# A change to a kernel

A Trainium2 kernel in Tile for eight cores. Each change is traced through the code before it is run; then its result is given, and at the end why.

## The inputs

From the reference program:

~~~python
D_MODEL = 1024
BATCH = 1
SEQ = 256
DEPTH = 2
N_HYB = (DEPTH + 1) // 2
N_REC = DEPTH // 2
NORM_EPS = 1e-6
CONV_K = 4
D_FF = 2816
D_SSM = D_MODEL
SSM_HEAD_DIM = 64
SSM_HEADS = D_SSM // SSM_HEAD_DIM
SSM_GROUPS = 2
SSM_STATE = 128
SSM_CONV_DIM = D_SSM + 2 * SSM_GROUPS * SSM_STATE
SSD_CHUNK = 128
FOX_HEAD_DIM = 128
FOX_HEADS = 8
D_FOX = FOX_HEADS * FOX_HEAD_DIM
Q_BLOCK = 128
HYB_IN = D_SSM + SSM_CONV_DIM + SSM_HEADS + 3 * D_FOX + FOX_HEADS
D_RNN = D_MODEL
RNN_BLOCKS = 8
RNN_BLOCK = D_RNN // RNN_BLOCKS
RG_LRU_C = 8.0
kernel_name = "hybrid_ssd_fox_rglru_macaron_sandwich"
~~~

The reference program's inputs, by name, type and shape, before any split over the cores:

~~~text
x: bfloat16 [1, 256, 1024]
norm_g: bfloat16 [2, 6, 1024]
ffn_w_in: bfloat16 [2, 2, 1024, 5632]
ffn_w_out: bfloat16 [2, 2, 2816, 1024]
hyb_w_in: bfloat16 [1, 1024, 5656]
ssm_conv_w: bfloat16 [1, 4, 1536]
ssm_conv_b: bfloat16 [1, 1536]
ssm_dt_bias: bfloat16 [1, 16]
ssm_a_log: bfloat16 [1, 16]
ssm_d: bfloat16 [1, 16]
ssm_norm_g: bfloat16 [1, 1024]
fox_b_f: bfloat16 [1, 8]
hyb_w_out: bfloat16 [1, 2048, 1024]
rec_w_in: bfloat16 [1, 1024, 2048]
rec_conv_w: bfloat16 [1, 4, 1024]
rec_conv_b: bfloat16 [1, 1024]
rec_w_a: bfloat16 [1, 8, 128, 128]
rec_b_a: bfloat16 [1, 1024]
rec_w_x: bfloat16 [1, 8, 128, 128]
rec_b_x: bfloat16 [1, 1024]
rec_lambda: bfloat16 [1, 1024]
rec_w_out: bfloat16 [1, 1024, 1024]
~~~

## The kernel

This version passes the check below. Parts that the changes do not touch are left out, as marked.

~~~python
import contextlib
import numpy as np
import concourse.bass as bass
from concourse import mybir
BF = mybir.dt.bfloat16
F32 = mybir.dt.float32
ALU = mybir.AluOpType
ACT = mybir.ActivationFunctionType
AX = mybir.AxisListType
ALL = ("core_a", "core_b", "hbm")
P = 128
NC = 8
NT = 128
TS = NT // NC
D = 1024
DC = 8
# ... lines 17 to 20 left out
def input_shard_spec():
    return {
# ... lines 23 to 32 left out
        "ssm_dt_bias": (None, ALL),
        "ssm_a_log": (None, ALL),
        "ssm_d": (None, ALL),
        "fox_b_f": (None, ALL),
    }
def kernel(tc, ins, outs):
    nc = tc.nc
    out = outs[0]
    import ml_dtypes
    idx = np.arange(P)
    cb = np.zeros((P, 128 + 128 + 128 + TS), np.float32)
    cb[:, 0:128] = np.eye(P)
# ... lines 45 to 60 stand in the diff
        tc.sbuf_pool(name="wk", bufs=2) as K,
        tc.psum_pool(name="ps", bufs=1) as PS,
# ... lines 63 to 71 stand in the diff
            return PS.tile([P, n], dt, name=tag, tag=tag, bufs=bufs)
        xtok = [st([P, D], BF, f"xtok{h}") for h in range(2)]
        cbt = st([P, 400], BF, "cbt")
        gst = st([96, P], BF, "gst")
        xown = st([2 * TS, D], BF, "xown")
        nc.sync.dma_start(out=xtok[0][:], in_=ins["x"][0, 0:P, :])
        nc.scalar.dma_start(out=cbt[:], in_=cb_d[:, :])
        nc.scalar.dma_start(out=xtok[1][:], in_=ins["x"][0, P:2 * P, :])
        nc.scalar.preload_act_table_set("natural_log_exp_and_others")
        pid_s = nc.sync.partition_id()
        nc.sync.dma_start(out=gst[:], in_=ins["norm_g"].rearrange("l j (c d) -> (l j c) d", d=P))
        ident = cbt[:, 0:128]
        ones = cbt[:, 128:256]
        maskU = cbt[:, 256:384]
        sel = cbt[:, 384:400]
# ... lines 87 to 89 left out
        def queue_load(dst, src, first):
            todo.append((dst, src, first))
        def load_now(n):
            for _ in range(n):
                dst, src, _f = todo.pop(0)()
                nc.sync.dma_start(out=dst, in_=src)
        def load_after(gate, n):
            for _ in range(n):
                dst, src, first = todo.pop(0)()
                nc.gpsimd.tensor_copy(out=first, in_=gate)
                nc.sync.dma_start(out=dst, in_=src)
        def queue_ffn(i):
# ... lines 102 to 104 left out
            def lin(g):
                if g == 0:
                    t = W.tile([P, DC, 2, FP], BF, name=f"win{i}", tag="win", bufs=2)
# ... lines 108 to 110 left out
                return t[:, :, g, 0:FF], src[:, :, bass.ds(pid_s * FF + g * 2816, FF)], t[0:1, 0, g, 0:1]
            def lout(k):
                if k == 0:
                    o = W.tile([P, 3, D], BF, name=f"wout{i}", tag="wout", bufs=2)
# ... lines 115 to 123 left out
        for h in range(2):
            nc.sync.dma_start(out=xown[h * TS:(h + 1) * TS, :], in_=ins["x"][0, bass.ds(pid_s * TS + h * P, TS), :])
        pid_g = nc.gpsimd.partition_id()
        grp = pid_s // 4
        grg = pid_g // 4
        pst = st([16, P], BF, "pst")
# ... lines 130 to 139 stand in the diff
            nc.gpsimd.dma_start(out=pst[12 + j:13 + j, :], in_=cbias[:, bass.ds(offs[j], P)])
        nc.gpsimd.dma_start(out=pst[15:16, :], in_=ins["ssm_norm_g"][:, :])
        nc.sync.dma_start(out=pstr[0:4, :], in_=ins["rec_conv_w"][0])
        for j, n in enumerate(("rec_conv_b", "rec_b_a", "rec_b_x", "rec_lambda")):
            nc.sync.dma_start(out=pstr[4 + j:5 + j, :], in_=ins[n][:, :])
# ... lines 145 to 156 stand in the diff
        nc.sync.dma_start(out=hwin[:, :, 1, :], in_=hw[:, :, bass.ds(grp * P + 2048, P)])
        nc.sync.dma_start(out=hwin[:, :, 2, :], in_=hw[:, :, bass.ds(grp * P + 2304, P)])
        wdf = W.tile([P, DC, 3], BF, name="wdf")
        nc.sync.dma_start(out=wdf[:, :, 0:2], in_=hw[:, :, bass.ds(pid_s * 2 + 2560, 2)])
        nc.sync.dma_start(out=wdf[:, :, 2:3], in_=hw[:, :, bass.ds(pid_s + 5648, 1)])
        hwout = W.tile([P, 2, D], BF, name="hwout")
        def simple(dst, src, first):
            todo.append(lambda: (dst, src, first))
        simple(hwin[:, :, 3, :], hw[:, :, bass.ds(pid_s * P, P)], hwin[0:1, 0, 3, 0:1])
        for j in range(3):
            simple(hwin[:, :, 4 + j, :], hw[:, :, bass.ds(pid_s * P + 2576 + 1024 * j, P)], hwin[0:1, 0, 4 + j, 0:1])
        for j in range(2):
            simple(hwout[:, j, :], ins["hyb_w_out"][0, bass.ds(pid_s * P + 1024 * j, P), :], hwout[0:1, j, 0:1])
        queue_ffn(1)
        queue_ffn(2)
        rwin = W.tile([P, DC, 2, P], BF, name="rwin")
        rsrc = ins["rec_w_in"][0].rearrange("(c p) f -> p c f", p=P)
        for j in range(2):
            simple(rwin[:, :, j, :], rsrc[:, :, bass.ds(pid_s * P + 1024 * j, P)], rwin[0:1, 0, j, 0:1])
        rwa = W.tile([P, 2, P], BF, name="rwa")
        simple(rwa[:, 0, :], ins["rec_w_a"][0, 0], rwa[0:1, 0, 0:1])
        simple(rwa[:, 1, :], ins["rec_w_x"][0, 0], rwa[0:1, 1, 0:1])
        rwout = W.tile([P, D], BF, name="rwout")
        simple(rwout[:], ins["rec_w_out"][0], rwout[0:1, 0:1])
        queue_ffn(3)
        release = {
            (0, "a", 0): 2, (0, "a", 1): 2, (0, "g", 0): 2,
            (1, "x", 0): 2, (1, "x", 1): 2,
            (1, "a", 0): 1, (1, "a", 1): 1, (1, "g", 0): 2, (1, "g", 1): 1,
            (2, "a", 0): 1, (2, "a", 1): 3,
# ... lines 187 to 198 stand in the diff
                s = cc.sems[sem_i[0]]
                sem_i[0] += 1
                inc = cc.remote_dma_broadcast_einops(dst, src, remote_sem=s, **pat)
                cc.wait_inc(s, inc, acquire=[dst])
            epsc = st([P, 1], F32, "epsc")
            nc.vector.memset(epsc[:], EPS)
            coef = [st([P, 3, TS], F32, f"coef{h}") for h in range(2)]
            for h in range(2):
                nc.vector.memset(coef[h][:, 0, :], 1.0)
            def sigmoid_neg_ln(dst, src, gc):
                nc.vector.tensor_scalar(out=gc, in0=src, scalar1=-43.0, scalar2=None, op0=ALU.max)
                nc.scalar.activation(out=dst, in_=gc, func=ACT.Exp, scale=-1.0)
                nc.scalar.activation(out=dst, in_=dst, func=ACT.Ln, bias=1.0)
                nc.scalar.activation(out=dst, in_=dst, func=ACT.Exp, scale=-1.0)
            def warm(gate, n):
                t = mm_t(tag="y", bufs=2)
                for _ in range(n):
                    nc.tensor.matmul(t[:], ones, gate, start=True, stop=True)
            gps = PS.tile([P, 96], BF, name="gps", tag="ss", bufs=1)
            nc.tensor.transpose(gps[:], gst[:], ident[0:96, 0:96])
            gT = st([P, 12, DC], F32, "gT")
            nc.vector.tensor_copy(out=gT[:], in_=gps[:].rearrange("p (n c) -> p n c", c=DC))
            for l in range(2):
                for j in (1, 5):
                    n = l * 6 + j
                    nc.vector.tensor_scalar(out=gT[:, n, :], in0=gT[:, n, :], scalar1=0.5, scalar2=None, op0=ALU.mult)
            def gb(l, j, n):
                return gT[:, l * 6 + j, :].unsqueeze(2).to_broadcast([P, DC, n])
# ... lines 227 to 233 stand in the diff
                else:
                    nc.vector.scalar_tensor_tensor(out=junk[:], in0=xtok[h][:], scalar=1.0, in1=xtok[h][:], op0=ALU.mult, op1=ALU.mult, accum_out=ssum[:])
                r = kt([P, 1], F32, "r0")
                nc.scalar.activation(out=r[:], in_=ssum[:], func=ACT.Ln, scale=1.0 / D, bias=epsc[:])
                nc.scalar.activation(out=r[:], in_=r[:], func=ACT.Exp, scale=-0.5)
                dr = kt([P, P], BF, "dr")
                nc.vector.tensor_scalar(out=dr[:], in0=ident, scalar1=r[:], scalar2=None, op0=ALU.mult)
                xt = st([P, DC, P], BF, f"xn0_{h}")
                xps = [mm_t() for _ in range(2)]
                for c in range(DC):
                    nc.tensor.matmul(xps[c // 4][:, (c % 4) * P:(c % 4 + 1) * P], xtok[h][:, c * P:(c + 1) * P], dr[:], start=True, stop=True)
                nc.vector.tensor_tensor(out=xt[:, 0:4, :], in0=xps[0][:].rearrange("p (c t) -> p c t", c=4),
                                        in1=gT[:, 0, 0:4].unsqueeze(2).to_broadcast([P, 4, P]), op=ALU.mult)
                for c in range(4, 8):
                    nc.scalar.activation(out=xt[:, c, :], in_=xps[1][:, (c - 4) * P:(c - 3) * P], func=ACT.Copy, scale=gT[:, 0, c:c + 1])
                xn0.append(xt)
# ... lines 250 to 252 left out
            def carry(h, x, gnext):
                xres[h] = x
                g1 = kt([P, DC, TS], F32, f"xg1_{h}")
                nc.gpsimd.tensor_tensor(out=g1[:], in0=x[:], in1=gb(*gnext, TS), op=ALU.mult)
                xg1[h] = g1
                k = kt([P, DC, 3, TS], BF, f"stk{h}")
                nc.gpsimd.tensor_tensor(out=k[:, :, 0, :], in0=x[:], in1=x[:], op=ALU.mult)
                stk[h] = k
            def own_setup():
                xop = PS.tile([P, DC, 2 * TS], BF, name="xop", tag="ss", bufs=1)
                for c in range(DC):
                    nc.tensor.transpose(xop[:, c, :], xown[:, c * P:(c + 1) * P], ident[0:2 * TS, 0:2 * TS])
                for h in range(2):
                    t = kt([P, DC, TS], F32, f"xres{h}", bufs=2)
                    nc.vector.tensor_copy(out=t[:], in_=xop[:, :, h * TS:(h + 1) * TS])
                    carry(h, t, (0, 2))
            def act_in(s, h):
                if s == 0:
                    return lambda c: xn0[h][:, c, :]
                t = agr[s - 1][h]
                return lambda c: t[:, :, c * TS:(c + 1) * TS]
            last_mm = [None]
            pin = []
            def send(s, h, ys):
                o = snd[s % 2][h]
# ... lines 278 to 284 stand in the diff
                w, wo = win[i], wout[i]
                hT = kt([P, 3, P], BF, "hT")
                pss, gss = [], []
                for m in range(3):
                    ps = mm_t()
                    pss.append(ps)
                    for c in range(DC):
                        nc.tensor.matmul(ps[:, 0:P], w[:, c, 0, m * P:(m + 1) * P], xin(c), start=(c == 0), stop=(c == DC - 1))
                    gc = kt([P, P], F32, "tm", bufs=3)
                    sg = kt([P, P], F32, "th", bufs=3)
                    sigmoid_neg_ln(sg[:], ps[:, 0:P], gc[:])
                    gs = kt([P, P], F32, "h1", bufs=3)
                    nc.gpsimd.tensor_tensor(out=gs[:], in0=gc[:], in1=sg[:], op=ALU.mult)
                    gss.append(gs)
                for m in range(3):
                    for c in range(DC):
                        nc.tensor.matmul(pss[m][:, P:2 * P], w[:, c, 1, m * P:(m + 1) * P], xin(c), start=(c == 0), stop=(c == DC - 1))
                    nc.vector.tensor_tensor(out=hT[:, m, :], in0=gss[m][:], in1=pss[m][:, P:2 * P], op=ALU.mult)
                ys = [mm_t(tag="y", bufs=2) for _ in range(2)]
                for m, n in ((0, 0), (1, 0), (0, 1), (1, 1), (2, 0), (2, 1)):
                    last_mm[0] = nc.tensor.matmul(ys[n][:], hT[:, m, :], wo[:, m, n * 512:(n + 1) * 512], start=(m == 0), stop=(m == 2))
                send(s, h, ys)
            last_act = [None]
            xbs = [None, None]
# ... lines 309 to 316 stand in the diff
                nc.vector.tensor_tensor(out=yg[:], in0=yr[:], in1=gb(*gpost, TS), op=ALU.mult)
                s1 = PS.tile([P, TS], F32, name="s1", tag="ss", bufs=1)
                for c in range(DC):
                    nc.tensor.matmul(s1[:], ones, sq[:, c, :], start=(c == 0), stop=(c == DC - 1))
                last = gnext is None
                x = xres[h]
                cf_ = coef[h]
                ln1 = kt([P, TS], F32, "ln1")
                nc.scalar.activation(out=ln1[:], in_=s1[:], func=ACT.Ln, scale=1.0 / D, bias=epsc[:])
                nc.scalar.activation(out=cf_[:, 1, :], in_=ln1[:], func=ACT.Exp, scale=-0.5)
                r1 = cf_[:, 1, :].unsqueeze(1).to_broadcast([P, DC, TS])
                if last:
                    t = kt([P, DC, TS], F32, "t1")
                    nc.vector.tensor_tensor(out=t[:], in0=yg[:], in1=r1, op=ALU.mult)
                    xn = kt([P, DC, TS], BF, "xfin")
                    nc.vector.tensor_tensor(out=xn[:], in0=t[:], in1=x[:], op=ALU.add)
# ... lines 333 to 339 stand in the diff
                    nc.sync.dma_start(out=out[0, h * P:(h + 1) * P, :], in_=fin[h][:])
                    return
                k = stk[h]
                nc.scalar.activation(out=cf_[:, 2, :], in_=ln1[:], func=ACT.Exp, scale=-1.0)
                nc.vector.scalar_tensor_tensor(out=k[:, :, 1, :], in0=yg[:], scalar=2.0, in1=x[:], op0=ALU.mult, op1=ALU.mult)
                nc.scalar.activation(out=k[:, :, 2, :], in_=yg[:], func=ACT.Square)
                y1 = kt([P, DC, TS], F32, "yy1")
                nc.vector.tensor_tensor(out=y1[:], in0=yg[:], in1=gb(*gnext, TS), op=ALU.mult)
                s2 = PS.tile([P, 3, TS], F32, name="s2", tag="ss2", bufs=1)
                for c in range(DC):
                    nc.tensor.matmul(s2[:].rearrange("p k t -> p (k t)"), ones, k[:, c, :, :].rearrange("p k t -> p (k t)"), start=(c == 0), stop=(c == DC - 1))
                q = kt([P, 3, TS], F32, "q")
                nc.vector.tensor_tensor(out=q[:], in0=s2[:], in1=cf_[:], op=ALU.mult)
                v2 = kt([P, TS], F32, "v2")
                nc.vector.tensor_reduce(out=v2[:], in_=q[:].rearrange("p k t -> p t k"), axis=AX.X, op=ALU.add)
                t1 = kt([P, DC, TS], F32, "t1")
                nc.vector.tensor_tensor(out=t1[:], in0=y1[:], in1=r1, op=ALU.mult)
                nc.vector.tensor_tensor(out=t1[:], in0=t1[:], in1=xg1[h][:], op=ALU.add)
                r2 = kt([P, TS], F32, "r2")
                nc.scalar.activation(out=r2[:], in_=v2[:], func=ACT.Ln, scale=1.0 / D, bias=epsc[:])
                last_act[0] = nc.scalar.activation(out=r2[:], in_=r2[:], func=ACT.Exp, scale=-0.5)
                xb = kt([P, DC, TS], BF, "xb")
                nc.vector.tensor_tensor(out=xb[:], in0=t1[:], in1=r2[:].unsqueeze(1).to_broadcast([P, DC, TS]), op=ALU.mult)
                exch(agr[s][h][:], xb[:].rearrange("p c t -> p (c t)"), repeat="R p f -> S p R f")
                load_after(xb[0:1, 0, 0:1], release.get((s, "g", h), 0))
                xbs[h] = xb
                t = kt([P, DC, TS], F32, "t2")
                nc.gpsimd.tensor_tensor(out=t[:], in0=yg[:], in1=r1, op=ALU.mult)
                xn = kt([P, DC, TS], F32, f"xres{h}", bufs=2)
                nc.gpsimd.tensor_tensor(out=xn[:], in0=t[:], in1=x[:], op=ALU.add)
                if gnn is not None:
                    carry(h, xn, gnn)
                else:
                    xres[h] = xn
            for h in range(2):
                ffn_pre(0, 0, h)
            with contextlib.ExitStack() as stack:
# ... lines 377 to 385 stand in the diff
                pT = st([P, 24], F32, "pT")
# ... lines 387 to 399 stand in the diff
                dgs = st([P, 15, P], BF, "dgs")
                for j in range(15):
                    nc.vector.tensor_scalar(out=dgs[:, j, :], in0=ident, scalar1=pT[:, j:j + 1], scalar2=None, op0=ALU.mult)
# ... lines 403 to 410 stand in the diff
                nc.vector.memset(rbuf[:, 0:3], 0.0)
# ... lines 412 to 511 stand in the diff
                    for j in range(2):
                        nc.tensor.matmul(py[:], Xp[b][:, j, :], m[:, j, :], start=(n == 0), stop=(n == 2 * len(Ms) - 1))
                        n += 1
                y1 = kt([P, P], F32, "y1")
# ... lines 516 to 538 stand in the diff
                nc.vector.tensor_reduce(out=mx[:], in_=lg[:, 0:nk], axis=AX.X, op=ALU.max, negate=True)
                pe = kt([P, 2 * P], F32, "pe")
                rs = kt([P, 1], F32, "rs")
                nc.scalar.activation(out=pe[:, 0:nk], in_=lg[:, 0:nk], func=ACT.Exp, bias=mx[:], accum_out=rs[:])
                ri = kt([P, 1], F32, "ri")
                nc.vector.reciprocal(out=ri[:], in_=rs[:])
                pn = kt([P, 2 * P], BF, "pn")
                nc.vector.tensor_scalar(out=pn[:, 0:nk], in0=pe[:, 0:nk], scalar1=ri[:], scalar2=None, op0=ALU.mult)
                pt = PS.tile([P, 2 * P], BF, name="pt", tag="y", bufs=2)
                for b in range(h + 1):
                    nc.tensor.transpose(pt[:, b * P:(b + 1) * P], pn[:, b * P:(b + 1) * P], ident)
                pts = kt([P, 2 * P], BF, "pts")
                nc.vector.tensor_copy(out=pts[:, 0:nk], in_=pt[:, 0:nk])
                po = PS.tile([P, P], F32, name="po", tag="y", bufs=2)
                for b in range(h + 1):
# ... lines 554 to 570 stand in the diff
            wT = st([P, 2, P], F32, "wT")
            def rec_pre1(s, h):
                xin = act_in(s, h)
                ps = mm_t()
                for j in (1, 0):
                    for c in range(DC):
                        nc.tensor.matmul(ps[:, j * P:(j + 1) * P], rwin[:, c, j, :], xin(c), start=(c == 0), stop=(c == DC - 1))
                t0 = h * P
                nc.vector.tensor_copy(out=rbuf[:, 3 + t0:3 + t0 + P], in_=ps[:, P:2 * P])
                pc = mm_t()
                for k in range(4):
                    nc.tensor.matmul(pc[:, 0:P], dgr[:, k, :], rbuf[:, t0 + k:t0 + k + P], start=(k == 0), stop=False)
                nc.tensor.matmul(pc[:, 0:P], dgr[:, 4, :], ones, start=False, stop=True)
                xc = kt([P, P], BF, "xc")
                nc.vector.tensor_copy(out=xc[:], in_=pc[:, 0:P])
                pg = mm_t()
                for j in range(2):
                    nc.tensor.matmul(pg[:, j * P:(j + 1) * P], rwa[:, j, :], xc[:], start=True, stop=True)
                th = kt([P, 2, P], F32, "thr")
                for j in range(2):
                    set0.append(nc.scalar.activation(out=th[:, j, :], in_=pg[:, j * P:(j + 1) * P], func=ACT.Tanh, scale=0.5, bias=ph[:, 21 + j:22 + j]))
                tt = kt([P, P], F32, "tta")
                set0.append(nc.scalar.activation(out=tt[:], in_=th[:, 0, :], func=ACT.Tanh, scale=cl5[:, 1:2], bias=cl5[:, 1:2]))
                a = kt([P, P], F32, "aa")
                set0.append(nc.scalar.activation(out=a[:], in_=th[:, 0, :], func=ACT.Exp, scale=cl5[:, 0:1], bias=cl5[:, 0:1]))
                d1 = kt([P, P], F32, "d1")
# ... lines 597 to 600 left out
                ix = kt([P, P], F32, "ix")
                nc.vector.scalar_tensor_tensor(out=ix[:], in0=th[:, 1, :], scalar=1.0, in1=pc[:, 0:P], op0=ALU.add, op1=ALU.mult)
                x2 = kt([P, P], F32, "x2")
                nc.scalar.activation(out=x2[:], in_=ps[:, 0:P], func=ACT.Square)
                nc.vector.tensor_scalar(out=x2[:], in0=x2[:], scalar1=0.044715, scalar2=1.0, op0=ALU.mult, op1=ALU.add)
                x3 = kt([P, P], F32, "x3")
                nc.vector.tensor_tensor(out=x3[:], in0=x2[:], in1=ps[:, 0:P], op=ALU.mult)
                tg = kt([P, P], F32, "tg")
                set0.append(nc.scalar.activation(out=tg[:], in_=x3[:], func=ACT.Tanh, scale=float(np.sqrt(2.0 / np.pi))))
                g2 = kt([P, P], F32, "g2")
                nc.vector.scalar_tensor_tensor(out=g2[:], in0=tg[:], scalar=1.0, in1=ps[:, 0:P], op0=ALU.add, op1=ALU.mult)
                recs[h] = (a, ix, g2)
            def rec_root():
                sw = kt([P, 2, P], F32, "sw")
# ... lines 615 to 617 left out
            def rec_pre2(s, h):
                a, ix, g2 = recs[h]
                uu = kt([P, P], F32, "uu")
                nc.vector.tensor_tensor(out=uu[:], in0=ix[:], in1=recs["sw"][:, h, :], op=ALU.mult)
                nc.vector.tensor_tensor_scan(out=hsc[h][:], data0=a[:], data1=uu[:], initial=(0.0 if h == 0 else hsc[0][:, P - 1:P]), op0=ALU.mult, op1=ALU.add)
                hr = kt([P, P], BF, "hr")
                nc.vector.scalar_tensor_tensor(out=hr[:], in0=hsc[h][:], scalar=0.5, in1=g2[:], op0=ALU.mult, op1=ALU.mult)
                ys = [mm_t(tag="y", bufs=2) for _ in range(2)]
# ... lines 626 to 662 left out
~~~

## The check

Each version is built for the chip and then run in the instruction-level simulator with its race detector on. The run must end, and the outputs must be finite and agree with the reference within bounds. A version can fail by a data race, a semaphore race, a deadlock, NaN or inf, wrong values, a read of memory that it has not written, or a refusal by the build. The simulator fills memory that was never written with NaN and refuses most reads of bytes that still belong to an earlier tile. Tile gives a tile its slot at its first write; tiles of one tag take their slots in the order in which the code first writes them, while other ready work may be reordered; a deadlock over slots is found when the kernel is built.

## Change 1, to the kernel above

~~~diff
--- before.py
+++ after.py
@@ -45,16 +45,19 @@
     cb[:, 128:256] = 1.0
     cb[:, 256:384] = (idx[None, :] >= idx[:, None])
     cb[:, 384:400] = (idx[:, None] % TS == np.arange(TS)[None, :])
-    cf = np.zeros((P, 128 + 384), np.float32)
+    cf = np.zeros((P, 128 + 128 + 3), np.float32)
     cf[:, 0:128] = np.where(idx[None, :] <= idx[:, None], 0.0, NEG)
-    cf[:, 128:512] = 1.0
-    cf[:, 128] = cf[:, 256] = cf[:, 384] = 0.0
-    gmn = np.zeros((2, NC, 128), np.float32)
-    gmn[0, 0:4] = 1.0
-    gmn[1, 4:8] = 1.0
+    cf[:, 128:256] = (idx[None, :] % TS == idx[:, None] % TS) & (idx[None, :] // 64 == idx[:, None] // 64)
+    cf[:, 256:259] = (1.0, 1.0, -1.0)
+    c3 = np.zeros((3, 516), np.float32)
+    for j in range(3):
+        c3[j, j * P:(j + 1) * P] = 1.0
+    c3[:, 384:387] = np.eye(3)
+    c3[:, 387] = (1.0, 1.0, -1.0)
+    c3[:, 388:516] = 1.0
     cb_d = nc.inline_tensor(cb.astype(ml_dtypes.bfloat16), name="const_bf")
     cf_d = nc.inline_tensor(cf, name="const_f32")
-    gm_d = nc.inline_tensor(gmn, name="const_gm")
+    c3_d = nc.inline_tensor(c3, name="const_3")
     with (
         tc.sbuf_pool(name="wts", bufs=1) as W,
         tc.sbuf_pool(name="per", bufs=1) as S,
@@ -63,9 +66,9 @@
     ):
         def st(shape, dt, name):
             return S.tile(shape, dt, name=name)
-        one_buf = {"junk", "u", "au", "dtb", "thc", "sgc", "L1", "M1", "seg", "kb", "bc", "jk", "vt"}
-        shared_tag = {"aa": "thz", "tta": "zz", "d1": "gmk", "ix": "rg", "uu": "y2", "thr": "L",
-                      "tg": "y1", "g2": "jk2", "hr": "ysm", "xc": "sqy", "sw": "lg", "tm": "tm", "dr": "sqy"}
+        one_buf = {"junk", "L1", "M1", "seg", "bc", "vt"}
+        shared_tag = {"aa": "zc", "tta": "zz", "d1": "gmk", "ix": "gcx", "uu": "y2", "thr": "L", "x2": "sgx", "x3": "y1",
+                      "hr": "ysm", "xc": "sqy", "sw": "lg", "dr": "sqy"}
         def kt(shape, dt, name, bufs=None):
             return K.tile(shape, dt, name=name, tag=shared_tag.get(name, name), bufs=1 if name in one_buf and name not in shared_tag else bufs)
         def mm_t(dt=F32, n=512, tag="mm", bufs=3):
@@ -130,10 +133,11 @@
         pstr = st([8, P], BF, "pstr")
         cw, cbias = ins["ssm_conv_w"], ins["ssm_conv_b"]
         offs = [pid_g * P, grg * P + 1024, grg * P + 1280]
-        hs = st([P, 5], BF, "hs")
-        nc.gpsimd.dma_start(out=hs[:, 0:2], in_=ins["ssm_dt_bias"][0].partition_broadcast(P))
-        nc.gpsimd.dma_start(out=hs[:, 2:3], in_=ins["fox_b_f"][0].partition_broadcast(P))
-        nc.gpsimd.dma_start(out=hs[:, 3:5], in_=ins["ssm_a_log"][0].partition_broadcast(P))
+        hs = st([P, 2], BF, "hs")
+        nc.gpsimd.dma_start(out=hs[:], in_=ins["ssm_a_log"][0].partition_broadcast(P))
+        bst = st([3, 1], BF, "bst")
+        nc.gpsimd.dma_start(out=bst[0:2, :], in_=ins["ssm_dt_bias"][0].rearrange("(a b) -> a b", b=1))
+        nc.gpsimd.dma_start(out=bst[2:3, :], in_=ins["fox_b_f"][0].rearrange("(a b) -> a b", b=1))
         for j in range(3):
             nc.gpsimd.dma_start(out=pst[4 * j:4 * j + 4, :], in_=cw[0, :, bass.ds(offs[j], P)])
         for j in range(3):
@@ -145,12 +149,12 @@
         dsk = st([P, 1], BF, "dsk")
         for j in range(2):
             nc.gpsimd.dma_start(out=dsk[64 * j:64 * j + 64, :], in_=ins["ssm_d"][0, j:j + 1].partition_broadcast(64))
-        cft = st([P, 512], F32, "cft")
+        cft = st([P, 259], F32, "cft")
         nc.sync.dma_start(out=cft[:], in_=cf_d[:, :])
         negm = cft[:, 0:128]
-        rmask = cft[:, 128:512]
-        gm = st([NC, P], F32, "gm")
-        nc.sync.dma_start(out=gm[:], in_=gm_d[bass.ds(grp, 1)].rearrange("g r p -> (g r) p"))
+        gmask = cft[:, 128:256]
+        c3t = st([3, 516], F32, "c3t")
+        nc.sync.dma_start(out=c3t[:], in_=c3_d[:, :])
         hw = ins["hyb_w_in"][0].rearrange("(c p) f -> p c f", p=P)
         hwin = W.tile([P, DC, 7, P], BF, name="hwin")
         nc.sync.dma_start(out=hwin[:, :, 0, :], in_=hw[:, :, bass.ds(pid_s * P + 1024, P)])
@@ -187,12 +191,12 @@
             (3, "a", 0): 1, (3, "a", 1): 1, (3, "g", 0): 2,
         }
         NS = 6
-        snd = [[st([P, D], BF, f"snd{s}_{h}") for h in range(2)] for s in range(2)]
-        rcv = [[st([P, D], BF, f"rcv{s}_{h}") for h in range(2)] for s in range(NS)]
+        snd = [[st([P, D + 2 * s], BF, f"snd{s}_{h}") for h in range(2)] for s in range(2)]
+        rcv = [[st([P, D + 2 if s == 1 else D], BF, f"rcv{s}_{h}") for h in range(2)] for s in range(NS)]
+        rcvF = [st([P, D], BF, f"rcvF{h}") for h in range(2)]
         agr = [[st([P, NC, P], BF, f"agr{s}_{h}") for h in range(2)] for s in range(NS - 1)]
         fin = [st([P, D], BF, f"fin{h}") for h in range(2)]
-        sqr = [st([NC, P], F32, f"sqr{h}") for h in range(2)]
-        shared = [t[:] for r in rcv for t in r] + [t[:] for r in agr for t in r] + [t[:] for t in fin] + [t[:] for t in sqr]
+        shared = [t[:] for r in rcv for t in r] + [t[:] for r in agr for t in r] + [t[:] for t in fin] + [t[:] for t in rcvF]
         with tc.collective(replica_groups=[list(range(8))], shared_outs=shared, sems=4 * NS + 2) as cc:
             sem_i = [0]
             def exch(dst, src, **pat):
@@ -227,7 +231,7 @@
             xn0 = []
             warm(cbt[:, 0:128].unsqueeze(1).to_broadcast([P, 4, P]), 6)
             for h in range(2):
-                junk = kt([P, D], BF, "junk")
+                junk = snd[0][h]
                 ssum = kt([P, 1], F32, "ssum")
                 if h == 0:
                     nc.scalar.activation(out=junk[:], in_=xtok[h][:], func=ACT.Square, accum_out=ssum[:])
@@ -278,7 +282,7 @@
                 e0 = nc.vector.tensor_copy(out=o[:, 0:512], in_=ys[0][:])
                 e1 = nc.scalar.copy(out=o[:, 512:1024], in_=ys[1][:])
                 pin[:] = [last_mm[0], e0, e1]
-                exch(rcv[s][h][:], o[:], rearrange="R (S a) f -> S (R a) f")
+                exch(rcv[s][h][:], o[:, 0:D], rearrange="R (S a) f -> S (R a) f")
                 load_after(o[0:1, 0:1], release.get((s, "a", h), 0))
             def ffn_pre(s, i, h):
                 xin = act_in(s, h)
@@ -309,8 +313,20 @@
             def post(s, h, gpost, gnext, gnn):
                 rc = rcv[s][h]
                 yr = PS.tile([P, DC, TS], F32, name="yr", tag="yr", bufs=1)
-                for c in range(DC):
-                    nc.tensor.matmul(yr[:, c, :], rc[:, c * P:(c + 1) * P], sel, start=True, stop=True)
+                if s == 1:
+                    pgn = PS.tile([P, 1], F32, name="pgn", tag="ss", bufs=1)
+                    nc.tensor.matmul(pgn[:], gmask, rc[:, D:D + 2].bitcast(F32), start=True, stop=True)
+                    rg = kt([P, 1], F32, "rgc")
+                    nc.scalar.activation(out=rg[:], in_=pgn[:], func=ACT.Ln, scale=1.0 / 512, bias=epsc[:])
+                    nc.scalar.activation(out=rg[:], in_=rg[:], func=ACT.Exp, scale=-0.5)
+                    selr = kt([P, TS], BF, "selr")
+                    nc.vector.tensor_scalar(out=selr[:], in0=sel, scalar1=rg[:], scalar2=None, op0=ALU.mult)
+                    for c in range(DC):
+                        nc.tensor.matmul(yr[:, c, :], rcvF[h][:, c * P:(c + 1) * P], sel, start=True, stop=False)
+                        nc.tensor.matmul(yr[:, c, :], rc[:, c * P:(c + 1) * P], selr[:], start=False, stop=True)
+                else:
+                    for c in range(DC):
+                        nc.tensor.matmul(yr[:, c, :], rc[:, c * P:(c + 1) * P], sel, start=True, stop=True)
                 sq = kt([P, DC, TS], BF, "sq")
                 nc.scalar.activation(out=sq[:], in_=yr[:], func=ACT.Square)
                 yg = kt([P, DC, TS], F32, "yg")
@@ -333,7 +349,7 @@
                     tp = PS.tile([TS, D], BF, name="tp", tag="yr", bufs=1)
                     for c in range(DC):
                         nc.tensor.transpose(tp[:, c * P:(c + 1) * P], xn[:, c, :], ident)
-                    ob = kt([P, D], BF, "xs0")[0:TS, :]
+                    ob = snd[0][h][0:TS, :]
                     nc.vector.tensor_copy(out=ob[:, 0:512], in_=tp[:, 0:512])
                     nc.scalar.copy(out=ob[:, 512:1024], in_=tp[:, 512:1024])
                     exch(fin[h][:], ob, repeat="R a f -> S (R a) f")
@@ -377,9 +393,9 @@
                 for i in pin:
                     stack.enter_context(tc.issue_after(i.ins))
                 own_setup()
-            Xp = acol = bias3 = cbuf = dcol = dgr = dgs = hsf = pT = ph = pps = rbuf = wdn = None
+            Xp = acol = b3 = cbuf = dcol = dgr = dgs = pT = ph = pps = rbuf = cl5 = None
             def mixer_setup():
-                nonlocal Xp, acol, bias3, cbuf, dcol, dgr, dgs, hsf, pT, ph, pps, rbuf, wdn
+                nonlocal Xp, acol, b3, cbuf, dcol, dgr, dgs, pT, ph, pps, rbuf, cl5
                 pps = PS.tile([P, 24], BF, name="pps", tag="ss", bufs=1)
                 nc.tensor.transpose(pps[:, 0:16], pst[:], ident[0:16, 0:16])
                 nc.tensor.transpose(pps[:, 16:24], pstr[:], ident[0:8, 0:8])
@@ -387,13 +403,11 @@
                 nc.vector.tensor_copy(out=pT[:], in_=pps[:])
                 ph = st([P, 24], F32, "ph")
                 nc.vector.tensor_scalar(out=ph[:], in0=pT[:], scalar1=0.5, scalar2=None, op0=ALU.mult)
-                hsf = st([P, 5], F32, "hsf")
-                nc.vector.tensor_copy(out=hsf[:], in_=hs[:])
-                bias3 = st([P, 3], F32, "bias3")
-                nc.vector.tensor_copy(out=bias3[:, 0:2], in_=hsf[:, 0:2])
-                nc.vector.tensor_scalar(out=bias3[:, 2:3], in0=hsf[:, 2:3], scalar1=-1.0, scalar2=None, op0=ALU.mult)
+                b3 = st([3, 1], F32, "b3")
+                nc.vector.tensor_tensor(out=b3[:], in0=bst[:], in1=c3t[:, 387:388], op=ALU.mult)
+                nc.vector.tensor_tensor(out=wdf[:], in0=wdf[:], in1=cft[:, 256:259].unsqueeze(1).to_broadcast([P, DC, 3]), op=ALU.mult)
                 acol = st([P, 2], F32, "acol")
-                nc.scalar.activation(out=acol[:], in_=hsf[:, 3:5], func=ACT.Exp)
+                nc.scalar.activation(out=acol[:], in_=hs[:], func=ACT.Exp)
                 nc.vector.tensor_scalar(out=acol[:], in0=acol[:], scalar1=-1.0, scalar2=None, op0=ALU.mult)
                 dcol = st([P, 1], F32, "dcol")
                 nc.vector.tensor_copy(out=dcol[:], in_=dsk[:])
@@ -403,8 +417,6 @@
                 dgr = st([P, 5, P], BF, "dgr")
                 for j in range(5):
                     nc.vector.tensor_scalar(out=dgr[:, j, :], in0=ident, scalar1=pT[:, 16 + j:17 + j], scalar2=None, op0=ALU.mult)
-                wdn = W.tile([P, DC, 1], BF, name="wdn")
-                nc.vector.tensor_scalar(out=wdn[:], in0=wdf[:, :, 2:3], scalar1=-1.0, scalar2=None, op0=ALU.mult)
                 cbuf = st([P, 3, 3 + 2 * P], BF, "cbuf")
                 nc.vector.memset(cbuf[:, :, 0:3], 0.0)
                 rbuf = st([P, 3 + 2 * P], BF, "rbuf")
@@ -412,100 +424,124 @@
                 Xp = [st([P, 2, P], BF, f"Xp{h}") for h in range(2)]
                 for h in range(2):
                     nc.vector.memset(Xp[h][:], 0.0)
+                lb = st([P, 3], F32, "lb")
+                nc.scalar.activation(out=lb[:, 0:1], in_=pT[:, 23:24], func=ACT.Abs)
+                nc.scalar.activation(out=lb[:, 0:1], in_=lb[:, 0:1], func=ACT.Exp, scale=-1.0)
+                nc.scalar.activation(out=lb[:, 0:1], in_=lb[:, 0:1], func=ACT.Ln, bias=1.0)
+                nc.vector.tensor_scalar(out=lb[:, 1:2], in0=pT[:, 23:24], scalar1=-1.0, scalar2=0.0, op0=ALU.mult, op1=ALU.max)
+                nc.vector.tensor_tensor(out=lb[:, 2:3], in0=lb[:, 0:1], in1=lb[:, 1:2], op=ALU.add)
+                cl5 = st([P, 2], F32, "cl5")
+                nc.vector.tensor_scalar(out=cl5[:, 0:1], in0=lb[:, 2:3], scalar1=-4.0, scalar2=None, op0=ALU.mult)
+                nc.vector.tensor_scalar(out=cl5[:, 1:2], in0=lb[:, 2:3], scalar1=4.0, scalar2=None, op0=ALU.mult)
             sx = [st([P, 3, P], BF, f"sx{h}") for h in range(2)]
             qk = [st([P, 2, P], BF, f"qk{h}") for h in range(2)]
             vn = [st([P, P], BF, f"vn{h}") for h in range(2)]
-            cum = [st([P, 3, P], F32, f"cum{h}") for h in range(2)]
-            ccol = [st([P, 2], F32, f"ccol{h}") for h in range(2)]
-            cl5 = st([P, 2], F32, "cl5")
+            cols = [st([P, 6], F32, f"cols{h}") for h in range(2)]
+            last0 = st([P, 3], F32, "last0")
+            cumf0 = st([P, P], F32, "cumf0")
+            sndF = xtok
+            sndS = snd[1]
             def hyb_pre(s, h):
                 xin = act_in(s, h)
-                def proj(ps, col, j):
+                t0 = h * P
+                def proj(o, j):
                     for c in range(DC):
-                        nc.tensor.matmul(ps[:, col * P:(col + 1) * P], hwin[:, c, j, :], xin(c), start=(c == 0), stop=(c == DC - 1))
-                pd = mm_t()
-                for j in range(3):
-                    for c in range(DC):
-                        nc.tensor.matmul(pd[:, j * P:(j + 1) * P], (wdf[:, c, j:j + 1] if j < 2 else wdn[:, c, :]).to_broadcast([P, P]), xin(c), start=(c == 0), stop=(c == DC - 1))
+                        nc.tensor.matmul(o, hwin[:, c, j, :], xin(c), start=(c == 0), stop=(c == DC - 1))
+                pd = PS.tile([3, P], F32, name="pd", tag="ss", bufs=1)
+                for c in range(DC):
+                    nc.tensor.matmul(pd[:], wdf[:, c, :], xin(c), start=(c == 0), stop=(c == DC - 1))
                 p1 = mm_t()
-                for j in range(3):
-                    proj(p1, j, j)
-                nu = 3 * P + (1 if h == 0 else 0)
-                u = kt([P, 3 * P + 1], F32, "u")
-                nc.vector.tensor_tensor(out=u[:, 0:3 * P].rearrange("p (j t) -> p j t", j=3), in0=pd[:, 0:3 * P].rearrange("p (j t) -> p j t", j=3),
-                                        in1=bias3[:].unsqueeze(2).to_broadcast([P, 3, P]), op=ALU.add)
-                if h == 0:
-                    nc.vector.tensor_scalar(out=u[:, 3 * P:nu], in0=pT[:, 23:24], scalar1=-1.0, scalar2=None, op0=ALU.mult)
-                au = kt([P, 3 * P + 1], F32, "au")
-                nc.vector.scalar_tensor_tensor(out=au[:, 0:nu], in0=u[:, 0:nu], scalar=-1.0, in1=u[:, 0:nu], op0=ALU.mult, op1=ALU.min)
-                nc.scalar.activation(out=au[:, 0:nu], in_=au[:, 0:nu], func=ACT.Exp)
-                nc.scalar.activation(out=au[:, 0:nu], in_=au[:, 0:nu], func=ACT.Ln, bias=1.0)
-                dtb = kt([P, 3 * P + 1], F32, "dtb")
-                nc.vector.scalar_tensor_tensor(out=dtb[:, 0:nu], in0=u[:, 0:nu], scalar=0.0, in1=au[:, 0:nu], op0=ALU.max, op1=ALU.add)
-                if h == 0:
-                    nc.vector.tensor_scalar(out=cl5[:, 0:1], in0=dtb[:, 3 * P:nu], scalar1=-4.0, scalar2=None, op0=ALU.mult)
-                    nc.vector.tensor_scalar(out=cl5[:, 1:2], in0=dtb[:, 3 * P:nu], scalar1=4.0, scalar2=None, op0=ALU.mult)
-                cm = cum[h]
-                nc.vector.tensor_tensor_scan(out=cm[:].rearrange("p j t -> p (j t)"), data0=rmask, data1=dtb[:, 0:3 * P], initial=0.0, op0=ALU.mult, op1=ALU.add)
-                dtc = kt([P, 2], F32, "dtc")
-                jk = kt([P, P], F32, "jk")
-                for j in range(2):
-                    nc.vector.scalar_tensor_tensor(out=jk[:], in0=dtb[:, j * P:(j + 1) * P], scalar=1.0, in1=ident, op0=ALU.mult, op1=ALU.mult, accum_out=dtc[:, j:j + 1])
-                    nc.vector.scalar_tensor_tensor(out=jk[:], in0=cm[:, j, :], scalar=1.0, in1=ident, op0=ALU.mult, op1=ALU.mult, accum_out=ccol[h][:, j:j + 1])
-                t0 = h * P
-                nc.scalar.copy(out=cbuf[:, :, 3 + t0:3 + t0 + P], in_=p1[:, 0:3 * P].rearrange("p (j t) -> p j t", j=3))
+                for j in (1, 2, 0):
+                    proj(p1[:, j * P:(j + 1) * P], j)
+                ab = kt([3, P], F32, "ab")
+                nc.scalar.activation(out=ab[:], in_=pd[:], func=ACT.Abs, bias=b3[:])
+                mx0 = kt([3, P], F32, "mx0")
+                nc.vector.tensor_scalar(out=mx0[:], in0=pd[:], scalar1=b3[:], scalar2=0.0, op0=ALU.add, op1=ALU.max)
+                nc.scalar.activation(out=ab[:], in_=ab[:], func=ACT.Exp, scale=-1.0)
+                nc.scalar.activation(out=ab[:], in_=ab[:], func=ACT.Ln, bias=1.0)
+                dt3 = kt([3, P], F32, "dt3")
+                nc.vector.tensor_tensor(out=dt3[:], in0=mx0[:], in1=ab[:], op=ALU.add)
+                cum3 = kt([3, P], F32, "cum3")
+                nc.vector.tensor_tensor_scan(out=cum3[:], data0=c3t[:, 388:516], data1=dt3[:], initial=0.0, op0=ALU.mult, op1=ALU.add)
+                nc.scalar.copy(out=cbuf[:, 1:3, 3 + t0:3 + t0 + P], in_=p1[:, P:3 * P].rearrange("p (j t) -> p j t", j=2))
+                nc.vector.tensor_copy(out=cbuf[:, 0, 3 + t0:3 + t0 + P], in_=p1[:, 0:P])
                 load_after(cbuf[0:1, 0, 3 + t0:4 + t0], release.get((s, "x", h), 0))
                 p2 = mm_t()
-                for j in range(4):
-                    proj(p2, j, 3 + j)
-                pc = mm_t()
-                for j in range(3):
-                    o = pc[:, j * P:(j + 1) * P]
+                def conv(o, j):
                     for k in range(4):
                         nc.tensor.matmul(o, dgs[:, 4 * j + k, :], cbuf[:, j, t0 + k:t0 + k + P], start=(k == 0), stop=False)
                     nc.tensor.matmul(o, dgs[:, 12 + j, :], ones, start=False, stop=True)
-                thc = kt([P, 3 * P], F32, "thc")
-                sgc = kt([P, 3 * P], F32, "sgc")
-                sigmoid_neg_ln(sgc[:], pc[:, 0:3 * P], thc[:])
-                nc.vector.tensor_tensor(out=sx[h][:].rearrange("p j t -> p (j t)"), in0=sgc[:], in1=thc[:], op=ALU.mult)
-                thz = kt([P, P], F32, "thz")
-                zz = kt([P, P], F32, "zz")
-                sigmoid_neg_ln(zz[:], p2[:, 0:P], thz[:])
-                nc.gpsimd.tensor_tensor(out=zz[:], in0=zz[:], in1=thz[:], op=ALU.mult)
+                proj(p2[:, P:2 * P], 4)
+                pcb = mm_t()
+                for j in (1, 2):
+                    conv(pcb[:, (j - 1) * P:j * P], j)
+                gcb = kt([P, 2 * P], F32, "gcb")
+                sgb = kt([P, 2 * P], F32, "sgb")
+                sigmoid_neg_ln(sgb[:], pcb[:, 0:2 * P], gcb[:])
+                nc.vector.tensor_tensor(out=sx[h][:, 1:3, :].rearrange("p j t -> p (j t)"), in0=sgb[:], in1=gcb[:], op=ALU.mult)
+                pcx = PS.tile([P, P], F32, name="pcx", tag="y", bufs=2)
+                conv(pcx[:], 0)
+                gcx = kt([P, P], F32, "gcx")
+                sgx = kt([P, P], F32, "sgx")
+                sigmoid_neg_ln(sgx[:], pcx[:], gcx[:])
+                nc.vector.tensor_tensor(out=sx[h][:, 0, :], in0=sgx[:], in1=gcx[:], op=ALU.mult)
+                pcum = mm_t()
+                for j in range(3):
+                    nc.tensor.matmul(pcum[:, j * P:(j + 1) * P], c3t[:, j * P:(j + 1) * P], cum3[:], start=True, stop=True)
+                pcol = PS.tile([P, 6], F32, name="pcol", tag="ss", bufs=1)
+                nc.tensor.matmul(pcol[:, 0:3], cum3[:], c3t[:, 384:387], start=True, stop=True)
+                nc.tensor.matmul(pcol[:, 3:6], dt3[:], c3t[:, 384:387], start=True, stop=True)
+                cl = cols[h]
+                nc.scalar.copy(out=cl[:], in_=pcol[:])
+                if h == 0:
+                    nc.vector.tensor_copy(out=last0[:], in_=pcum[:].rearrange("p (j t) -> p j t", t=P)[:, 0:3, P - 1])
+                    nc.scalar.copy(out=cumf0[:], in_=pcum[:, 2 * P:3 * P])
+                seg = kt([P, 2, P], F32, "seg")
+                for j in range(2):
+                    nc.vector.tensor_scalar(out=seg[:, j, :], in0=pcum[:, j * P:(j + 1) * P], scalar1=cl[:, j:j + 1], scalar2=0.0, op0=ALU.subtract, op1=ALU.max)
+                L = kt([P, 2, P], F32, "L")
+                for j in range(2):
+                    nc.scalar.activation(out=L[:, j, :], in_=seg[:, j, :], func=ACT.Exp, scale=acol[:, j:j + 1])
+                nk = (h + 1) * P
+                kb = kt([P, 2 * P], F32, "kb")
+                if h == 1:
+                    nc.gpsimd.tensor_copy(out=kb[:, 0:P], in_=cumf0[:])
+                    nc.vector.scalar_tensor_tensor(out=kb[:, P:2 * P], in0=pcum[:, 2 * P:3 * P], scalar=last0[:, 2:3], in1=negm, op0=ALU.add, op1=ALU.add)
+                    bc = kt([P, 2], F32, "bc")
+                    nc.vector.tensor_tensor(out=bc[:], in0=last0[:, 0:2], in1=cols[0][:, 0:2], op=ALU.subtract)
+                    nc.vector.tensor_tensor(out=bc[:], in0=bc[:], in1=acol[:], op=ALU.mult)
+                    L1 = kt([P, 2, P], F32, "L1")
+                    for j in range(2):
+                        nc.scalar.activation(out=L1[:, j, :], in_=pcum[:, j * P:(j + 1) * P], func=ACT.Exp, scale=acol[:, j:j + 1], bias=bc[:, j:j + 1])
+                else:
+                    nc.vector.tensor_tensor(out=kb[:, 0:P], in0=pcum[:, 2 * P:3 * P], in1=negm, op=ALU.add)
+                proj(p2[:, 2 * P:3 * P], 5)
+                proj(p2[:, 3 * P:4 * P], 6)
+                proj(p2[:, 0:P], 3)
                 nc.vector.tensor_copy(out=qk[h][:].rearrange("p j t -> p (j t)"), in_=p2[:, P:3 * P])
                 vt = kt([P, P], BF, "vt")
                 nc.scalar.copy(out=vt[:], in_=p2[:, 3 * P:4 * P])
-                pv = PS.tile([P, P], BF, name="pv", tag="y", bufs=2)
-                nc.tensor.transpose(pv[:], vt[:], ident)
-                nc.scalar.copy(out=vn[h][:], in_=pv[:])
+                zc = kt([P, P], F32, "zc")
+                zz = kt([P, P], F32, "zz")
+                sigmoid_neg_ln(zz[:], p2[:, 0:P], zc[:])
+                nc.gpsimd.tensor_tensor(out=zz[:], in0=zz[:], in1=zc[:], op=ALU.mult)
+                pg = mm_t()
+                for b in range(h + 1):
+                    nc.tensor.matmul(pg[:, b * P:(b + 1) * P], sx[b][:, 1, :], sx[h][:, 2, :], start=True, stop=True)
                 px = PS.tile([P, P], BF, name="px", tag="y", bufs=2)
                 nc.tensor.transpose(px[:], sx[h][:, 0, :], ident)
                 for j in range(2):
-                    nc.vector.tensor_scalar(out=Xp[h][:, j, 64 * j:64 * j + 64], in0=px[:, 64 * j:64 * j + 64], scalar1=dtc[:, j:j + 1], scalar2=None, op0=ALU.mult)
-                pg = mm_t()
-                for b in range(h + 1):
-                    nc.tensor.matmul(pg[:, b * P:(b + 1) * P], sx[b][:, 1, :], sx[h][:, 2, :], start=True, stop=True)
-                seg = kt([P, 2, P], F32, "seg")
-                for j in range(2):
-                    nc.vector.tensor_scalar(out=seg[:, j, :], in0=cm[:, j, :], scalar1=ccol[h][:, j:j + 1], scalar2=0.0, op0=ALU.subtract, op1=ALU.max)
-                L = kt([P, 2, P], F32, "L")
-                for j in range(2):
-                    nc.scalar.activation(out=L[:, j, :], in_=seg[:, j, :], func=ACT.Exp, scale=acol[:, j:j + 1])
+                    nc.vector.tensor_scalar(out=Xp[h][:, j, 64 * j:64 * j + 64], in0=px[:, 64 * j:64 * j + 64], scalar1=cl[:, 3 + j:4 + j], scalar2=None, op0=ALU.mult)
                 gmk = kt([P, P], F32, "gmk")
                 nc.vector.tensor_tensor(out=gmk[:], in0=pg[:, h * P:(h + 1) * P], in1=maskU, op=ALU.mult)
                 M = kt([P, 2, P], BF, "M")
                 nc.vector.tensor_tensor(out=M[:], in0=L[:], in1=gmk[:].unsqueeze(1).to_broadcast([P, 2, P]), op=ALU.mult)
-                Ms = [(h, M)]
+                Ms = []
                 if h == 1:
-                    bc = kt([P, 2], F32, "bc")
-                    nc.vector.tensor_tensor(out=bc[:], in0=cum[0][:, 0:2, P - 1], in1=ccol[0][:], op=ALU.subtract)
-                    nc.vector.tensor_tensor(out=bc[:], in0=bc[:], in1=acol[:], op=ALU.mult)
-                    L1 = kt([P, 2, P], F32, "L1")
-                    for j in range(2):
-                        nc.scalar.activation(out=L1[:, j, :], in_=cm[:, j, :], func=ACT.Exp, scale=acol[:, j:j + 1], bias=bc[:, j:j + 1])
                     M1 = kt([P, 2, P], BF, "M1")
                     nc.vector.tensor_tensor(out=M1[:], in0=L1[:], in1=pg[:, 0:P].unsqueeze(1).to_broadcast([P, 2, P]), op=ALU.mult)
                     Ms.append((0, M1))
+                Ms.append((h, M))
                 py = PS.tile([P, P], F32, name="py", tag="y", bufs=2)
                 n = 0
                 for b, m in Ms:
@@ -516,23 +552,16 @@
                 nc.vector.scalar_tensor_tensor(out=y1[:], in0=sx[h][:, 0, :], scalar=dcol[:], in1=py[:], op0=ALU.mult, op1=ALU.add)
                 y2 = kt([P, P], F32, "y2")
                 nc.vector.tensor_tensor(out=y2[:], in0=y1[:], in1=zz[:], op=ALU.mult)
+                ysm = kt([P, P], BF, "ysm")
+                nc.vector.tensor_scalar(out=ysm[:], in0=y2[:], scalar1=pT[:, 15:16], scalar2=None, op0=ALU.mult)
                 sqy = kt([P, P], BF, "sqy")
                 nc.scalar.activation(out=sqy[:], in_=y2[:], func=ACT.Square)
-                pr = PS.tile([1, P], F32, name="pr", tag="ss", bufs=1)
-                nc.tensor.matmul(pr[:], ones[:, 0:1], sqy[:], start=True, stop=True)
-                srow = kt([1, P], F32, "srow")
-                nc.vector.tensor_copy(out=srow[:], in_=pr[:])
-                exch(sqr[h][:], srow[:], repeat="R p f -> S (R p) f")
-                nk = (h + 1) * P
-                kb = kt([P, 2 * P], F32, "kb")
-                if h == 1:
-                    nc.vector.tensor_copy(out=kb[:, 0:P], in_=cum[0][:, 2, :])
-                    nc.vector.scalar_tensor_tensor(out=kb[:, P:2 * P], in0=cm[:, 2, :], scalar=cum[0][:, 2, P - 1:P], in1=negm, op0=ALU.add, op1=ALU.add)
-                else:
-                    nc.vector.tensor_tensor(out=kb[:, 0:P], in0=cm[:, 2, :], in1=negm, op=ALU.add)
                 pS = mm_t()
                 for b in range(h + 1):
                     nc.tensor.matmul(pS[:, b * P:(b + 1) * P], qk[h][:, 0, :], qk[b][:, 1, :], start=True, stop=True)
+                pv = PS.tile([P, P], BF, name="pv", tag="y", bufs=2)
+                nc.tensor.transpose(pv[:], vt[:], ident)
+                nc.scalar.copy(out=vn[h][:], in_=pv[:])
                 lg = kt([P, 2, P], F32, "lg")[:].rearrange("p b t -> p (b t)")
                 nc.vector.scalar_tensor_tensor(out=lg[:, 0:nk], in0=pS[:, 0:nk], scalar=float(128 ** -0.5), in1=kb[:, 0:nk], op0=ALU.mult, op1=ALU.add)
                 mx = kt([P, 1], F32, "mx")
@@ -554,17 +583,24 @@
                     nc.tensor.matmul(po[:], vn[b][:], pts[:, b * P:(b + 1) * P], start=(b == 0), stop=(b == h))
                 ob = kt([P, P], BF, "obh")
                 nc.scalar.copy(out=ob[:], in_=po[:])
-                pq = PS.tile([P, P], F32, name="pq", tag="ss", bufs=1)
-                nc.tensor.matmul(pq[:], gm[:], sqr[h][:], start=True, stop=True)
-                r = kt([P, P], F32, "rg")
-                nc.scalar.activation(out=r[:], in_=pq[:], func=ACT.Ln, scale=1.0 / 512, bias=epsc[:])
-                nc.scalar.activation(out=r[:], in_=r[:], func=ACT.Exp, scale=-0.5)
-                ysm = kt([P, P], BF, "ysm")
-                nc.vector.scalar_tensor_tensor(out=ysm[:], in0=y2[:], scalar=pT[:, 15:16], in1=r[:], op0=ALU.mult, op1=ALU.mult)
-                ys = [mm_t(tag="y", bufs=2) for _ in range(2)]
-                for m, n in ((0, 0), (0, 1), (1, 0), (1, 1)):
-                    nc.tensor.matmul(ys[n][:], (ob if m == 0 else ysm)[:], hwout[:, 1 - m, n * 512:(n + 1) * 512], start=(m == 0), stop=(m == 1))
-                send(s, h, ys)
+                ysS = [mm_t(tag="y", bufs=2) for _ in range(2)]
+                for n in range(2):
+                    nc.tensor.matmul(ysS[n][:], ysm[:], hwout[:, 0, n * 512:(n + 1) * 512], start=True, stop=True)
+                pr = PS.tile([P, 1], F32, name="pr", tag="ss", bufs=1)
+                nc.tensor.matmul(pr[:], sqy[:], ones[:, 0:1], start=True, stop=True)
+                o = sndS[h]
+                nc.vector.tensor_copy(out=o[:, 0:512], in_=ysS[0][:])
+                nc.scalar.copy(out=o[:, 512:1024], in_=ysS[1][:])
+                nc.vector.tensor_copy(out=o[:, 1024:1026].bitcast(F32), in_=pr[:])
+                ysF = [mm_t(tag="y", bufs=2) for _ in range(2)]
+                for n in range(2):
+                    nc.tensor.matmul(ysF[n][:], ob[:], hwout[:, 1, n * 512:(n + 1) * 512], start=True, stop=True)
+                oF = sndF[h]
+                nc.vector.tensor_copy(out=oF[:, 0:512], in_=ysF[0][:])
+                nc.scalar.copy(out=oF[:, 512:1024], in_=ysF[1][:])
+                exch(rcv[s][h][:], o[:], rearrange="R (S a) f -> S (R a) f")
+                exch(rcvF[h][:], oF[:], rearrange="R (S a) f -> S (R a) f")
+                load_after(oF[0:1, 0:1], release.get((s, "a", h), 0))
             hsc = [st([P, P], F32, f"hsc{h}") for h in range(2)]
             recs = {}
             set0 = []
~~~

### Trace

**Step 1. Hunks.**
- Constants: `cf` is [128,259] (negm, `gmask`, signs); `c3` [3,516] replaces `gmn`.
- Tags: `one_buf` and `shared_tag` are rewritten.
- `hs` [P,2]; `bst` [3,1] filled by two DMAs.
- `cft` and `c3t` loads; `rmask` and `gm` gone.
- `snd[1]` and `rcv[1]` are 1026 wide; `rcvF` replaces `sqr`.
- `junk` and the final `ob` become `snd[0][h]`; `send` slices `o[:, 0:D]`.
- `post` at s=1: `pgn`, `selr`, two accumulating matmuls per chunk.
- `mixer_setup`: `b3`, signed `wdf`, `lb`, `cl5`.
- `hyb_pre`: three-row softplus and scan, reordered projections, two sends.

**Step 2. Constant columns.** `c3` has blocks at 0, 128, 256 (ending at 384), eye 384:387, signs 387, ones 388:516; 388+128=516. `cf`: 128+128+3=259, equal to the new `cft` width. `bst` rows 0:2 and 2:3 are all written before `b3[:]` reads them. `b3` is (b0, b1, -b2), and `wdf` is multiplied in place by (1,1,-1), exact in bf16. This matches the removed `bias3` and `wdn`.

**Step 3. Softplus rows.** `pd` is [3,128]: stationary `wdf[:, c, :]` is [128,3]. `ab` runs |u|, exp(-|u|), ln(1+.); `mx0` is max(u,0); the sum is softplus. The scan with ones gives cumulative sums per row, so the mask that separated three segments is not needed. Is `Abs` in the active activation table? The Trainium skill's ScalarE page lists abs among the filler functions of every set, and the back end places needed loads. `lb` computes the same for -lambda, feeding `cl5` with -4 and 4 as before; `cl5` is now nonlocal and read by `rec_pre1` at call time.

**Step 4. Broadcasts through TensorE.** `pcum` block j has stationary row j of ones, so out[p,t]=cum3[j,t]. `pcol[:, 0:3]` is cum3 transposed by the 3x3 eye, `3:6` is dt3 transposed. All operands are F32 with K=3, starting at partition 0. `last0` views 512 columns as four blocks and takes 0:3 at t=127, so column block 3, unwritten, is not read. `last0` and `cumf0` are written at h=0 and read at h=1 only. `kb` for h=1 is cumf0, then pcum+last0[2]+negm, as before.

**Step 5. Do several groups in one PSUM bank destroy each other?** A start matmul clears has_written bits over its bank and quadrants, not data. In `yr`, c=0 does start then add, and only then c=1 starts; c=7 likewise. Each group is closed before the next starts, so the clear costs nothing. `pcb`, `p2`, `pcol` and `p1` also run one group to its end at a time. The `py` list is now (0,M1),(1,M) for h=1: n=0 starts, n=3 stops; for h=0 n=1 stops.

**Step 6. Slots of "mm", 3.** Order: p1, p2, pcb, pcum, pg, pS. `pcum` needs p1 or another to be free; p1's two copies into `cbuf` precede it. `pg` needs pcb or another to be free; pcb's only reader is the max in `sigmoid_neg_ln`. `p2` stays held through proj 5, 6, 3. pS finds p2, pcb or pcum released. None of the releases depends on a later first write.

**Step 7. Slots of "y", 2, and "ss", 1.** y: pcx, px, py, pv, pt, po, ysS0, ysS1, ysF0, ysF1. ysS1 needs po released by the `obh` copy, or ysS0 by its own copy. ysF0 needs the ysS0 or the ysS1 copy, each of which needs only its matmul. Both ysS tiles are copied before ysF is first written. ss: pd, pcol, pr, then pgn and s1 in `post`; pd is read by `ab` and `mx0`, pcol by `cl`, pr by the copy into `o`, pgn by Ln. No cycle.

**Step 8. K tags.** `aa` shares `zc`, `ix` shares `gcx`, `x2` shares `sgx`, `x3` shares `y1`, each [P,P] F32 with two buffers. `recs` holds a, ix, g2 for two h: two live tiles in two slots. Earlier holders end inside `hyb_pre`. Space: `u`, `au`, `dtb`, `thc`, `sgc` (about 1.5 KiB each), `xs0` (4 KiB), `junk`, `cum` leave; `rcvF` 4 KiB, `gcb`/`sgb` 4 KiB, `c3t` 2 KiB and smaller ones enter. Growth is not large.

**Step 9. The statistic in columns 1024:1026.** `pr[t]` is the sum over d of `sqy[d,t]`, token on the partition, like `ysS`. The destination starts at byte 2048 in a row of 2052 bytes; both are multiples of 4, so the F32 view is aligned. All 1026 columns of `o` are written before `exch(rcv[s][h][:], o[:], ...)`. One question is that the low half of an F32 may look like a bf16 NaN during the transfer. Source and destination are both BF, so it is a plain copy and the value is read back only through `.bitcast(F32)`; no arithmetic takes the halves.

**Step 10. Group norm in `post`.** Row R*16+a of `rc` holds rank R's token a. `gmask` joins equal p%16 and equal p//64, thus ranks 0–3 or 4–7: 4×128=512 elements, matching `scale=1.0 / 512`. `selr` scales row (R,a) by its group's factor. The factor depends only on token and group, so moving it past `hwout` is exact algebra. `ysm` carries `pT[:, 15:16]` and `sqy` uses y2 without it, as earlier. `hwout[:, 0]` goes with ysm and `[:, 1]` with ob.

**Step 11. Semaphores and sources.** Exchanges: 12 rcv + 10 agr + 2 fin + 2 rcvF = 26 = 4*6+2. Each takes its own semaphore, and `cc.wait_inc(s, inc, acquire=[dst])` covers `rcvF`. Is `xtok` free as a send source? Its printed readers are the square and the `xps` matmuls of the pre-norm; Tile orders the overwrite after them. `snd[0][h]` takes junk, then sends 0, 2, 4, then the final rows: writes to one tracked tile. The full overwrite by `send(0,h)` clears the junk before any transfer. For s=3 and 5, `o[:, 0:D]` fits the 1024-wide `rcv`.

**Step 12. Removed send in hyb.** `send` also set `pin`; after hyb it keeps older instructions. An `issue_after` on an earlier instruction adds only a backward edge. Lines 626 to 662 are left out, so their use of `pin` is not judged.

**Step 13. Weighing.** No fault was followed to a failure. The riskiest new access is the F32 statistic inside the bf16 rows; `o[:, 1024:1026].bitcast(F32)` writes it in full at an aligned offset, and the exchange's `wait_inc` orders the read of `rc[:, D:D+2]`. The remaining doubt is a builder rule on the 2052-byte rows. The forecast is a pass.

Verdict before the run: it passes the check (chance of passing: 75 in 100).

### Result

The version produced NaN or inf.

~~~text
concourse.bass_interp.WorkerFailure: Worker process crashed during simulation: 4 (exit code 1)
Worker 4 raised bass_rust.NonfiniteError: snd1_0_169 has 1 nan elements, 0.0060916179337231965%
~~~

## Trying a fix

Worker 4 reports 1 NaN in `snd1_0_169`, the tile `snd[1][0]`, at 0.0060916179 percent: one element in 16416 = 16 × 1026, one receiver's slice of the widened tile. `o[:, 1024:1026].bitcast(F32)` writes the statistic as one F32, and `exch(rcv[s][h][:], o[:], ...)` reads that tile as BF. The F32's low 16 mantissa bits then stand as an element of their own; when bits 14 to 7 are all ones and a lower bit is set, a finite sum reads as bf16 NaN. Step 9 raised this and dismissed it because a copy does no arithmetic, but the simulator tests the source by its dtype. A repair must send two finite bf16 numbers that keep the precision: the rounded sum and its remainder, added in `post`. Viewing the whole push as F32 would also do, but changes the shared operands. No other printed send packs an F32.

~~~diff
--- before.py
+++ after.py
@@ -316,6 +316,7 @@
                 if s == 1:
                     pgn = PS.tile([P, 1], F32, name="pgn", tag="ss", bufs=1)
-                    nc.tensor.matmul(pgn[:], gmask, rc[:, D:D + 2].bitcast(F32), start=True, stop=True)
                     rg = kt([P, 1], F32, "rgc")
+                    nc.vector.tensor_tensor(out=rg[:], in0=rc[:, D:D + 1], in1=rc[:, D + 1:D + 2], op=ALU.add)
+                    nc.tensor.matmul(pgn[:], gmask, rg[:], start=True, stop=True)
                     nc.scalar.activation(out=rg[:], in_=pgn[:], func=ACT.Ln, scale=1.0 / 512, bias=epsc[:])
                     nc.scalar.activation(out=rg[:], in_=rg[:], func=ACT.Exp, scale=-0.5)
@@ -592,5 +593,6 @@
                 nc.vector.tensor_copy(out=o[:, 0:512], in_=ysS[0][:])
                 nc.scalar.copy(out=o[:, 512:1024], in_=ysS[1][:])
-                nc.vector.tensor_copy(out=o[:, 1024:1026].bitcast(F32), in_=pr[:])
+                nc.vector.tensor_copy(out=o[:, 1024:1025], in_=pr[:])
+                nc.vector.tensor_tensor(out=o[:, 1025:1026], in0=pr[:], in1=o[:, 1024:1025], op=ALU.subtract)
                 ysF = [mm_t(tag="y", bufs=2) for _ in range(2)]
                 for n in range(2):
~~~

Both trailing columns now hold ordinary rounded numbers, so a finite sum gives finite bf16 elements, and their sum keeps about 16 bits, ample for the norm. `rg` serves as matmul operand before Ln overwrites it, so no tile, slot or byte is added, and the exchange count stays 26. The risk lies in what the stop hid: `post` at s=1, `rcvF`, the reused `xtok` and `snd[0]` sources, and the left-out tail. Chance of passing: 77 in 100.

The patched version passed the check.

The pass shows that no source was found non-finite in that run and that the checked values stay within bounds; the patched version was not run on a chip. The patch cures the fault, but gives up part of fp32's precision, since two bf16 numbers keep about 16 bits, and the `pgn` matmul now depends on a Vector add of the two received columns. "A repair must send two finite bf16 numbers" is too strong: the same text allows an F32 view of the push, which no run tested.

## Why change 1 failed

The deciding rule is that the simulator judges the elements of a send's source by the operand's dtype. It comes from the message, which counts elements of the bf16 tile, and the pass agrees with it. Before the change the statistic travelled as F32 from `srow` to `sqr`, and `snd` held only bf16 results.

On a chip only the checker objects: the send is a bf16-to-bf16 copy, memcpy by default in the Trainium skill's DMA page, and the old reader restored the fp32 with `.bitcast(F32)`.

The trace in hindsight. Step 9 asked exactly the right question, whether "the low half of an F32 may look like a bf16 NaN during the transfer", and closed it with "it is a plain copy". That describes the chip's data movement. It assumed, without support, that the simulator tests only arithmetic for finiteness, although the check lists NaN or inf as a failure of its own, beside wrong values.

A count would have shown the risk. Random low bits hit an all-ones exponent about once in 256, and h=0 alone has 128 tokens on each of 8 cores, 1024 values, so about four NaN patterns are to be expected.

Step 13 named this access as the riskiest, but closed it by alignment and by `wait_inc`, neither of which touches the bit pattern, and put the remaining doubt on 2052-byte rows, which the patched version keeps and passes with.

To carry over. When a change packs fp32 bits into a bf16 tile, check the dtype under which every later instruction, sends included, reads those bytes: this simulator reports a low half that forms a bf16 NaN even if the transfer only copies it.
